# A change to a kernel

A Trainium2 kernel in Tile. Each change is traced through the code before it is run; then its result is given, and at the end why.

## The inputs

From the reference program:

~~~python
D_MODEL = 1024
BATCH = 1
SEQ = 256
DEPTH = 1
MLSTM_HEADS = 4
MLSTM_HEAD_DIM = 256
MLSTM_WIDTH = MLSTM_HEADS * MLSTM_HEAD_DIM
MLSTM_CONV = 4
MLSTM_CHUNK = 64
MOBA_HEADS = 8
MOBA_HEAD_DIM = 128
MOBA_WIDTH = MOBA_HEADS * MOBA_HEAD_DIM
MOBA_BLOCK = 256
MOBA_TOPK = 3
MOBA_Q_CHUNK = 32
NUM_BUCKETS = 32
REL_MAX_DISTANCE = 128
D_FF = 2816
FFN_CONV = 3
ALPHA = (2 * DEPTH) ** 0.25
BETA = (8 * DEPTH) ** -0.25
LN_EPS = 1e-5
SPLIT_SIZES = (MLSTM_WIDTH, MLSTM_WIDTH, MLSTM_WIDTH, MLSTM_WIDTH,
               MLSTM_HEADS, MLSTM_HEADS,
               MOBA_WIDTH, MOBA_WIDTH, MOBA_WIDTH,
               D_MODEL, D_MODEL)
N_IN = 4 * MLSTM_WIDTH + 2 * MLSTM_HEADS + 3 * MOBA_WIDTH + 2 * D_MODEL
MLSTM_V_START = 2 * MLSTM_WIDTH
MLSTM_F_START = 4 * MLSTM_WIDTH + MLSTM_HEADS
MOBA_V_START = 4 * MLSTM_WIDTH + 2 * MLSTM_HEADS + 2 * MOBA_WIDTH
kernel_name = "hybrid_mlstm_moba_convffn_deepnorm"
~~~

The reference program's inputs, by name, type and shape:

~~~text
x: float32 [1, 256, 1024]
w_in: float32 [1, 1024, 9224]
b_in: float32 [1, 9224]
conv_qk: float32 [1, 4, 2048]
mlstm_norm: float32 [1, 1024]
rel_bias: float32 [32, 8]
w_branch_a: float32 [1, 1024, 1024]
w_branch_b: float32 [1, 1024, 1024]
w_out: float32 [1, 1024, 1024]
ln1_g: float32 [1, 1024]
ln1_b: float32 [1, 1024]
w_up: float32 [1, 1024, 5632]
conv_ffn: float32 [1, 3, 5632]
w_down: float32 [1, 2816, 1024]
ln2_g: float32 [1, 1024]
ln2_b: float32 [1, 1024]
~~~

## The kernel

This version passes the check below. Parts that the changes do not touch are left out, as marked.

~~~python
import math
from contextlib import ExitStack
import numpy as np
import concourse.bass as bass
import concourse.tile as tile
from concourse import mybir
from concourse._compat import with_exitstack
F32 = mybir.dt.float32
F32R = mybir.dt.float32r
BF16 = mybir.dt.bfloat16
AF = mybir.ActivationFunctionType
ALU = mybir.AluOpType
PSUM = bass.MemoryType.PSUM
DRAM = bass.MemoryType.DRAM
P = 128
S = 256
D = 1024
KT = D // P
NG = 4
D_FF = 2816
NF = D_FF // P
NB = 32
REL_MAX = 128
ALPHA = 2.0 ** 0.25
EPS = 1e-5
ATT_SCALE = 128.0 ** -0.5
NEG = -1.0e30
LTOE = 384
WCOLS = KT * 264
V_BQM, V_BKM, V_BQB, V_BKB, V_BVB, V_BGA, V_BGB = 0, 8, 16, 24, 32, 40, 48
V_CQK, V_NORM, V_LN1G, V_LN1B, V_CFF = 56, 120, 128, 136, 144
NV = V_CFF + 3 * 2 * NF
O_QM, O_KM, O_VM, O_O, O_I, O_F = 0, 1024, 2048, 3072, 4096, 4100
O_QB, O_KB, O_VB, O_GA, O_GB = 4104, 5128, 6152, 7176, 8200
# ... lines 35 to 47 left out
class Kernel:
    def __init__(self, ctx, tc, wst, wif, xt, x, vec, rows, bif, rel, ident, onehot, sel, out):
        self.ctx, self.tc, self.nc = ctx, tc, tc.nc
        self.wst, self.wif_d, self.xt_d, self.x_d, self.vec_d = wst, wif, xt, x, vec
        self.rows_d, self.bif_d, self.rel_d = rows, bif, rel
        self.ident_d, self.onehot_d, self.sel_d, self.out = ident, onehot, sel, out
        self.order = chunk_order()
        self.raw, self.w, self.extra = {}, {}, {}
    def load(self, s):
        if s >= len(self.order):
            return
        t = self.stream.tile([P, 2048], F32, tag="raw", name=f"raw{s}", bufs=3)
        n = 2 if s == 1 else 1
        w = 2048 // n
        for i in range(n):
            self.nc.sync.dma_start(t[:, i * w:(i + 1) * w], self.wst[s, :, i * w:(i + 1) * w])
        self.raw[s] = t
    def split_into(self, wh, wl, raw):
        self.nc.scalar.copy(wh, raw)
        self.nc.vector.tensor_sub(wl, raw, wh.bitcast(F32))
    def split(self, s):
        if s >= len(self.order) or s in self.w:
            return
        raw = self.raw.pop(s)
        if s in self.extra:
            wh, wl = self.extra.pop(s)
        else:
            wh = self.stream.tile([P, WCOLS], F32R, tag="wh", name=f"wh{s}", bufs=3)
            wl = self.stream.tile([P, WCOLS], F32R, tag="wl", name=f"wl{s}", bufs=3)
        if s == 3:
            vh, vl = (t.rearrange("p (k f) -> p k f", k=KT) for t in (wh, wl))
            vr = raw.rearrange("p (k f) -> p k f", k=KT)
            for i in range(2):
                k = slice(4 * i, 4 * i + 4)
                self.split_into(vh[:, k, 0:256], vl[:, k, 0:256], vr[:, k, :])
            self.split_into(vh[:, :, 256:264], vl[:, :, 256:264], self.wif)
        else:
            for i in range(2):
                c = slice(i * 1024, (i + 1) * 1024)
                self.split_into(wh[:, c], wl[:, c], raw[:, c])
            wh, wl = wh[:, 0:2048], wl[:, 0:2048]
        self.w[s] = (wh, wl)
    def mm3(self, ps, ah, al, bh, bl, start, stop):
        mm = self.nc.tensor.matmul
        mm(ps, ah, bh, start=start, stop=False)
        mm(ps, ah, bl, start=False, stop=False)
        mm(ps, al, bh, start=False, stop=stop)
    def mm_feat(self, s, ps, xh, xl):
        wh, wl = self.w.pop(s)
        wh = wh.rearrange("p (k f) -> p k f", k=KT)
        wl = wl.rearrange("p (k f) -> p k f", k=KT)
        for j in range(2):
            c = slice(j * P, (j + 1) * P)
            for k in range(KT):
                self.mm3(ps[:, j, :], wh[:, k, c], wl[:, k, c], xh[:, k, :], xl[:, k, :], k == 0, k == KT - 1)
    def mm_tok(self, w, ps, xh, xl, toks=(0, 1), kouter=False):
        wh, wl = w
        wh = wh.rearrange("p (k f) -> p k f", k=KT)
        wl = wl.rearrange("p (k f) -> p k f", k=KT)
        todo = [(k, t) for k in range(KT) for t in toks] if kouter else [(k, t) for t in toks for k in range(KT)]
        for k, t in todo:
            c = slice(t * P, (t + 1) * P)
            self.mm3(ps[t], xh[:, k, c], xl[:, k, c], wh[:, k, :], wl[:, k, :], k == 0, k == KT - 1)
    def ps_main(self, name):
        return self.psum.tile([P, 2, 256], F32, tag="mm", name=name, bufs=3)
    def ps_side(self, shape, name):
        return self.psum.tile(shape, F32, tag="sd", name=name, bufs=5)
    def run(self):
        tc, nc, ctx = self.tc, self.nc, self.ctx
        const = ctx.enter_context(tc.tile_pool(name="const", bufs=1))
        self.stream = ctx.enter_context(tc.tile_pool(name="stream", bufs=3))
        self.psum = ctx.enter_context(tc.tile_pool(name="psum", bufs=1, space=PSUM))
        dram = ctx.enter_context(tc.tile_pool(name="dram", bufs=1, space=DRAM))
        self.const = const
        ctx.enter_context(tc.manual_schedule())
        y_cm = tc.tile_pool(name="y", bufs=1, side="right")
        yp = y_cm.__enter__()
        mix_cm = tc.tile_pool(name="mix", bufs=1)
        mp = mix_cm.__enter__()
        self.yp, self.mp = yp, mp
        pre_cm = tc.tile_pool(name="pre", bufs=1)
        self.xp = xp = pre_cm.__enter__()
        warm = xp.tile([P, 512], BF16, name="warm")
# ... lines 131 to 134 left out
        xraw = xp.tile([P, KT, S], F32, tag="xraw", name="xraw")
        xth = mp.tile([P, KT, S], F32R, name="xth")
        xtl = mp.tile([P, KT, S], F32R, name="xtl")
        raw0 = self.stream.tile([P, 2048], F32, tag="raw", name="raw0", bufs=3)
        for i in range(4):
            nc.sync.dma_start(xraw[:, 2 * i:2 * i + 2], self.xt_d[:, 2 * i:2 * i + 2])
            nc.scalar.dma_start(raw0[:, i * 512:(i + 1) * 512], self.wst[0, :, i * 512:(i + 1) * 512])
        self.load(1)
        bo = xp.tile([P, D], F32, name="bo")
        self.bvm = mp.tile([P, D], F32, name="bvm")
        bif = xp.tile([P, 8], F32, name="bif")
        ident = const.tile([P, P], F32, name="ident")
        vec = const.tile([P, NV], F32, name="vec")
        sel = const.tile([4, 4, P], F32, name="sel")
        rel = xp.tile([NB, 8], F32, name="rel")
        onehot = xp.tile([NB, LTOE], F32, name="onehot")
        self.wif = xp.tile([P, KT, 8], F32, name="wif")
        dma = nc.sync.dma_start
        dma(bo, self.rows_d[0:1, :].to_broadcast([P, D]))
        self.load(2)
        dma(self.wif, self.wif_d)
        dma(rel, self.rel_d)
        dma(onehot, self.onehot_d)
        dma(vec, self.vec_d)
        dma(ident, self.ident_d)
        dma(bif, self.bif_d.to_broadcast([P, 8]))
        dma(sel, self.sel_d)
        self.ident, self.vec, self.sel = ident, vec, sel
        wh0 = self.stream.tile([P, WCOLS], F32R, tag="wh", name="wh0", bufs=3)[:, 0:2048]
        wl0 = self.stream.tile([P, WCOLS], F32R, tag="wl", name="wl0", bufs=3)[:, 0:2048]
# ... lines 165 to 177 left out
        sigo = mp.tile([P, 2, D], F32, name="sigo")
        self.sigo = sigo
        self.sg = {"ga": yp.tile([P, KT, S], F32, name="sga"), "gb": yp.tile([P, KT, S], F32, name="sgb")}
        self.yah = yp.tile([P, KT, S], F32R, name="yah")
        self.yal = yp.tile([P, KT, S], F32R, name="yal")
        self.ybh = yp.tile([P, KT, S], F32R, name="ybh")
        self.ybl = yp.tile([P, KT, S], F32R, name="ybl")
        self.hl = {n: (mp.tile([P, 2, S], F32R, name=n + "h"), mp.tile([P, 2, S], F32R, name=n + "l"))
                   for n in ("qm", "km", "qb", "kb", "vb")}
        self.vmh = mp.tile([P, 2, 258], F32R, name="vmh")
        self.vml = mp.tile([P, 2, 258], F32R, name="vml")
        g.memset(self.vmh[:, :, 256:258].bitcast(F32), 1.0)
        g.memset(self.vml[:, :, 256:258].bitcast(F32), 0.0)
        self.cbuf = mp.tile([P, 2, S + 3], F32, name="cbuf")
        g.memset(self.cbuf[:, :, 0:3], 0.0)
        self.cv = {n: mp.tile([P, 2, S], F32, name="cv" + n) for n in ("qm", "km")}
        self.ones4 = xp.tile([4, 2 * S], F32, name="ones4")
        g.memset(self.ones4[:, 0:S], 1.0)
        g.memset(self.ones4[:, S:2 * S], 0.0)
        self.mhalf = const.tile([P, 2], F32, name="mhalf")
        g.memset(self.mhalf, -0.5)
        N = len(self.order)
        self.evac = {}
        self.side_pe = {}
        self.side_elem = {}
# ... lines 203 to 211 left out
        scratch = dram.tile([8, P * LTOE], F32, name="scratch")
        self.scratch = scratch
        att_cm = tc.tile_pool(name="att", bufs=1)
        post_cm = tc.tile_pool(name="post", bufs=1)
        mg_cm = tc.tile_pool(name="merged", bufs=1)
        ffn_cm = tc.tile_pool(name="ffn", bufs=1)
        ahead_cm = tc.tile_pool(name="ahead", bufs=1, side="right")
        first = {k: self.order.index((k, 0)) for k in ("wa", "wo", "up")}
        for s, (kind, i) in enumerate(self.order):
            if s - 1 in self.evac:
                self.evac.pop(s - 1)()
            for f in self.side_elem.pop(s, []):
                f()
            if s == 7:
                pre_cm.__exit__(None, None, None)
                self.open_att(att_cm.__enter__())
            if s == first["wa"]:
                att_cm.__exit__(None, None, None)
                mix_cm.__exit__(None, None, None)
                self.open_post(post_cm.__enter__())
                mg = mg_cm.__enter__()
                self.mgh = mg.tile([P, KT, S], F32R, name="mgh")
                self.mgl = mg.tile([P, KT, S], F32R, name="mgl")
            if s == first["wo"]:
                y_cm.__exit__(None, None, None)
                zp = ahead_cm.__enter__()
                for j in range(2):
                    self.extra[first["up"] + j] = tuple(
                        zp.tile([P, 2048], F32R, name=f"ahead{n}{j}") for n in "hl")
            if s == first["up"]:
                mg_cm.__exit__(None, None, None)
                self.fp = ffn_cm.__enter__()
            self.split(s + 2)
            if s in (first["wo"], first["wo"] + 1):
                self.load(s + 5)
                self.split(s + 4)
            else:
                self.load(s + 5)
            getattr(self, "step_" + kind)(s, i, bo)
            for f in self.side_pe.pop(s, []):
                f()
        self.finish()
        ahead_cm.__exit__(None, None, None)
        ffn_cm.__exit__(None, None, None)
        post_cm.__exit__(None, None, None)
    def open_att(self, ap):
        g = self.nc.gpsimd
        self.ap = ap
        self.pt = [(ap.tile([P, 4, P], F32R, name=f"pth{i}"), ap.tile([P, 4, P], F32R, name=f"ptl{i}"))
                   for i in range(2)]
        for h, l in self.pt:
            g.memset(h[:, 0, :].bitcast(F32), 0.0)
            g.memset(l[:, 0, :].bitcast(F32), 0.0)
        self.load_band(0)
    def load_band(self, g):
        self.toe = self.ap.tile([P, 2, S], F32, tag="toe", name=f"toe{g}", bufs=1)
        src = self.scratch[2 * g:2 * g + 2, 127:127 + P * (LTOE - 1)].rearrange("h (p c) -> p h c", c=LTOE - 1)
        self.nc.gpsimd.dma_start(self.toe, src[:, :, 0:S])
    def step_o(self, s, c, bo):
        nc = self.nc
        ps = [self.ps_main(f"ps_o{c}"), self.ps_side([P, 2, 256], f"ps_o{c}b")]
        ps = [t.rearrange("p a b -> p (a b)") for t in ps]
        n = 264 if c == 3 else 256
        self.mm_tok(self.w.pop(s), [t[:, 0:n] for t in ps], self.xth, self.xtl, kouter=(c < 2))
        if c == 3:
            self.psg = ps
        def evac():
            so = self.sigo[:, :, c * 256:(c + 1) * 256]
            for t in range(2):
                nc.vector.tensor_add(so[:, t, :], ps[t][:, 0:256], bo[:, c * 256:(c + 1) * 256])
            nc.scalar.activation(so, so, AF.Sigmoid)
        self.evac[s] = evac
    def step_conv(self, s, n, g):
        nc = self.nc
        ps = self.ps_main(f"ps_{n}{g}")
        self.mm_feat(s, ps, self.xth, self.xtl)
        vb = (V_BQM if n == "qm" else V_BKM) + 2 * g
        ct = (0 if n == "qm" else 8) + 2 * g
        buf, cv = self.cbuf, self.cv[n]
        vec = self.vec
        def tap(t, j):
            c = V_CQK + t * 16 + ct + j
            return vec[:, c:c + 1]
        def evac():
            for j in range(2):
                nc.scalar.activation(buf[:, j, 3:], ps[:, j, :], AF.Identity, bias=vec[:, vb + j:vb + j + 1])
            for j in range(2):
                nc.vector.tensor_scalar(cv[:, j, :], buf[:, j, 3:], tap(3, j), None, op0=ALU.mult)
            for t in (2, 1, 0):
                for j in range(2):
                    nc.vector.scalar_tensor_tensor(cv[:, j, :], buf[:, j, t:t + S], tap(t, j), cv[:, j, :],
                                                   op0=ALU.mult, op1=ALU.add)
            if n == "km":
                for m in ("qm", "km"):
                    nc.scalar.activation(self.cv[m], self.cv[m], AF.Silu)
                for m in ("qm", "km"):
                    h, l = self.hl[m]
                    nc.scalar.copy(h, self.cv[m])
                    nc.vector.tensor_sub(l, self.cv[m], h.bitcast(F32))
        self.evac[s] = evac
    def step_qm(self, s, g, *a):
        self.step_conv(s, "qm", g)
    def step_km(self, s, g, *a):
        self.step_conv(s, "km", g)
    def step_feat(self, s, n, g, voff):
        nc = self.nc
        ps = self.ps_main(f"ps_{n}{g}")
        self.mm_feat(s, ps, self.xth, self.xtl)
        h, l = self.hl[n]
        def evac():
            for j in range(2):
                b = self.vec[:, voff + 2 * g + j:voff + 2 * g + j + 1]
                nc.scalar.activation(h[:, j, :], ps[:, j, :], AF.Identity, bias=b)
                nc.vector.scalar_tensor_tensor(l[:, j, :], ps[:, j, :], b, h[:, j, :].bitcast(F32),
                                               op0=ALU.add, op1=ALU.subtract)
        self.evac[s] = evac
    def step_qb(self, s, g, *a):
        self.step_feat(s, "qb", g, V_BQB)
    def step_kb(self, s, g, *a):
        self.step_feat(s, "kb", g, V_BKB)
    def step_vm(self, s, g, *a):
        nc = self.nc
        ps = self.ps_main(f"ps_vm{g}")
        self.mm_tok(self.w.pop(s), [ps[:, 0, :], ps[:, 1, :]], self.xth, self.xtl)
        def evac():
            row = self.bvm[:, g * 256:(g + 1) * 256].unsqueeze(1).to_broadcast([P, 2, 256])
            tmp = self.mp.tile([P, 2, 256], F32, tag="vtmp", name=f"vtmp{g}")
            nc.vector.tensor_add(tmp, ps, row)
            nc.scalar.copy(self.vmh[:, :, 0:256], tmp)
            nc.vector.tensor_sub(self.vml[:, :, 0:256], tmp, self.vmh[:, :, 0:256].bitcast(F32))
        self.evac[s] = evac
    def step_vb(self, s, g, *a):
        nc = self.nc
        ps = self.ps_main(f"ps_vb{g}")
        self.mm_tok(self.w.pop(s), [ps[:, 0, :], ps[:, 1, :]], self.xth, self.xtl)
        h, l = self.hl["vb"]
        def evac():
            nc.scalar.copy(h, ps)
            nc.vector.tensor_sub(l, ps, h.bitcast(F32))
        self.evac[s] = evac
    def step_gate(self, s, n, g, voff):
        nc = self.nc
        ps = self.ps_main(f"ps_{n}{g}")
        self.mm_feat(s, ps, self.xth, self.xtl)
        def evac():
            for j in range(2):
                b = self.vec[:, voff + 2 * g + j:voff + 2 * g + j + 1]
                nc.scalar.activation(self.sg[n][:, 2 * g + j, :], ps[:, j, :], AF.Identity, bias=b)
        self.evac[s] = evac
    def step_ga(self, s, g, *a):
        self.step_gate(s, "ga", g, V_BGA)
    def step_gb(self, s, g, *a):
        self.step_gate(s, "gb", g, V_BGB)
    def rel_bias_expand(self, rel, onehot):
        nc = self.nc
        st = {}
        def pe():
            ps = self.ps_side([8, LTOE], "ps_rel")
            nc.tensor.matmul(ps, rel, onehot, start=True, stop=True)
            st["ps"] = ps
        def elem():
            ev = self.xp.tile([8, LTOE], F32, name="ev")
            nc.vector.tensor_scalar(ev, st["ps"], 1.0 / ATT_SCALE, None, op0=ALU.mult)
            nc.vector.memset(ev[:, 256:LTOE], NEG)
            nc.gpsimd.dma_start(self.scratch.rearrange("h (p c) -> h p c", p=P),
                                ev.unsqueeze(1).to_broadcast([8, P, LTOE]))
        self.side_pe.setdefault(0, []).append(pe)
        self.side_elem.setdefault(1, []).append(elem)
    def gates_schedule(self, bif):
        nc, mp = self.nc, self.xp
        st = {}
        v = nc.vector
        def e0():
            gt = mp.tile([P, 2, 8], F32, name="gt")
            for t in range(2):
                v.tensor_add(gt[:, t, :], self.psg[t][:, 256:264], bif)
            st["gt"] = gt
        def p0():
            ps = self.ps_side([4, 2, S], "ps_gt")
            for w in range(2):
                for t in range(2):
                    nc.tensor.transpose(ps[:, w, t * P:(t + 1) * P], st["gt"][:, t, 4 * w:4 * w + 4], self.ident)
            st["ps"] = ps
        def e1():
            ps = st["ps"]
            big = mp.tile([P, KT, S], F32, tag="xraw", name="gates")
            fs, t1, F, G, M, nFM = (big[0:4, k, :] for k in range(6))
            nM = self.mp.tile([4, S], F32, name="g_nM")
            one, zero = self.ones4[:, 0:S], self.ones4[:, S:2 * S]
            v.tensor_copy(fs, ps[:, 1, :])
            v.scalar_tensor_tensor(t1, fs, -1.0, fs, op0=ALU.mult, op1=ALU.min)
            nc.scalar.activation(t1, t1, AF.Exp)
            nc.scalar.activation(t1, t1, AF.Ln, bias=1.0)
            v.scalar_tensor_tensor(fs, fs, 0.0, t1, op0=ALU.min, op1=ALU.subtract)
            v.tensor_tensor_scan(F, one, fs, 0.0, op0=ALU.mult, op1=ALU.add)
            v.tensor_sub(G, ps[:, 0, :], F)
            v.tensor_tensor_scan(M, zero, G, 0.0, op0=ALU.max, op1=ALU.max)
            v.tensor_scalar(nM, M, -1.0, None, op0=ALU.mult)
            v.scalar_tensor_tensor(nFM, F, -1.0, M, op0=ALU.mult, op1=ALU.subtract)
            st.update(G=G, nFM=nFM)
            self.nM = nM
        def p1():
            ps = self.ps_side([P, 2, 2, 4], "ps_gc")
            for w, n in enumerate(("G", "nFM")):
                for t in range(2):
                    nc.tensor.transpose(ps[:, w, t, :], st[n][:, t * P:(t + 1) * P], self.ident[0:4, 0:4])
            st["gc"] = ps
        def e2():
            self.gcol = self.const.tile([P, 2, 4], F32, name="gcol")
            self.floor = self.const.tile([P, 2, 4], F32, name="floor")
            v.tensor_copy(self.gcol, st["gc"][:, 0])
            nc.scalar.activation(self.floor, st["gc"][:, 1], AF.Exp)
        b = self.start_g[0]
        self.side_elem.setdefault(b, []).append(e0)
        self.side_pe.setdefault(b, []).append(p0)
        self.side_elem.setdefault(b + 1, []).append(e1)
        self.side_pe.setdefault(b + 2, []).append(p1)
        self.side_elem.setdefault(b + 3, []).append(e2)
    def group_schedule(self, g):
        nc = self.nc
        v, a = nc.vector, nc.scalar
        st = {}
        b = self.start_g[g]
        def pe_s():
            qh, ql = self.hl["qm"]
            kh, kl = self.hl["km"]
            psw = self.ps_side([P, S], f"psw{g}")
            nc.tensor.matmul(psw, self.sel[:, g, :], self.nM, start=True, stop=True)
            pss = self.ps_side([P, 2, S], f"pss{g}")
            for i, t in enumerate((1, 0)):
                c = slice(t * P, (t + 1) * P)
                for k in range(2):
                    self.mm3(pss[:, i, :], kh[:, k, c], kl[:, k, c], qh[:, k, :], ql[:, k, :], k == 0, k == 1)
            st["psw"], st["pss"] = psw, pss
        def el_s():
            wt = self.ap.tile([P, 3, P], F32, tag="wt", name=f"wt{g}")
# ... lines 448 to 452 left out
            sp = self.ap.tile([P, 3, P], F32, tag="sp", name=f"sp{g}")
            src = st["pss"].rearrange("p t c -> p (t c)")[:, P:]
            v.scalar_tensor_tensor(sp.rearrange("p t c -> p (t c)"), src, 1.0 / 16.0,
                                   wt.rearrange("p t c -> p (t c)"), op0=ALU.mult, op1=ALU.mult)
            sph = self.ap.tile([P, 3, P], F32R, tag="sph", name=f"sph{g}")
            spl = self.ap.tile([P, 3, P], F32R, tag="spl", name=f"spl{g}")
            a.copy(sph, sp)
            v.tensor_sub(spl, sp, sph.bitcast(F32))
            st["sp"] = (sph, spl)
        def pe_n():
            sph, spl = st["sp"]
            n0 = self.ps_side([P, 258], f"psn0_{g}")
            n1 = self.ps_side([P, 258], f"psn1_{g}")
            vh, vl = self.vmh, self.vml
            self.mm3(n0, sph[:, 1, :], spl[:, 1, :], vh[:, 0, :], vl[:, 0, :], True, True)
            self.mm3(n1, sph[:, 2, :], spl[:, 2, :], vh[:, 0, :], vl[:, 0, :], True, False)
            self.mm3(n1, sph[:, 0, :], spl[:, 0, :], vh[:, 1, :], vl[:, 1, :], False, True)
            st["n"] = (n0, n1)
        def el_n1():
            mv = self.ap.tile([P, 2, 2], F32, tag="mv", name=f"mv{g}")
            den = self.ap.tile([P, 2], F32, tag="den", name=f"den{g}")
            scl = self.ap.tile([P, 2], F32, tag="scl", name=f"scl{g}")
            yt = self.ap.tile([P, 2, S], F32, tag="yt", name=f"yt{g}")
            bs = self.ap.tile([P, 2, 6], F32, tag="bs", name=f"bs{g}")
            n = st["n"]
            T = range(2)
# ... lines 479 to 497 left out
        def el_n2():
            yt, scl = st["yt"], st["scl"]
            v.tensor_mul(scl, scl, st["den"])
            for t in range(2):
                a.activation(yt[:, t, :], yt[:, t, :], AF.Copy, scale=scl[:, t:t + 1])
        def pe_y():
            psy = self.ps_side([P, 2, S], f"psy{g}")
            for j in range(2):
                for t in range(2):
                    nc.tensor.transpose(psy[:, j, t * P:(t + 1) * P], st["yt"][:, t, j * P:(j + 1) * P], self.ident)
            st["psy"] = psy
        def el_y():
            for j in range(2):
                c = 2 * g + j
                gain = self.vec[:, V_NORM + c:V_NORM + c + 1]
                a.activation(self.yah[:, c, :], st["psy"][:, j, :], AF.Copy, scale=gain)
                v.scalar_tensor_tensor(self.yal[:, c, :], st["psy"][:, j, :], gain, self.yah[:, c, :].bitcast(F32),
                                       op0=ALU.mult, op1=ALU.subtract)
        def pe_l(i):
            qh, ql = self.hl["qb"]
            kh, kl = self.hl["kb"]
            ps = self.ps_side([P, 2, S], f"psl{g}_{i}")
            for t in range(2):
                c = slice(t * P, (t + 1) * P)
                self.mm3(ps[:, t, :], qh[:, i, c], ql[:, i, c], kh[:, i, :], kl[:, i, :], True, True)
            st["l", i] = ps
        def el_l(i):
            h = 2 * g + i
            ps = st["l", i]
            lg = self.ap.tile([P, 3, P], F32, tag="lg", name=f"lg{h}", bufs=2)
            mx = self.ap.tile([P, 2], F32, tag="mx", name=f"mx{h}", bufs=2)
            sm = self.ap.tile([P, 2], F32, tag="sm", name=f"sm{h}", bufs=2)
            seg = ((lg[:, 0, :], ps[:, 0, 0:P], self.toe[:, i, P:2 * P]),
                   (lg[:, 1:3, :].rearrange("p t c -> p (t c)"), ps[:, 1, :], self.toe[:, i, :]))
            for t, (o, p, tb) in enumerate(seg):
                v.tensor_tensor_reduce(out=o, in0=p, in1=tb, scale=ATT_SCALE, scalar=-3.0e38, op0=ALU.add, op1=ALU.max,
                                       accum_out=mx[:, t:t + 1])
            v.tensor_scalar(mx, mx, -1.0, None, op0=ALU.mult)
            for t, (o, p, tb) in enumerate(seg):
                a.activation(o, o, AF.Exp, bias=mx[:, t:t + 1], accum_out=sm[:, t:t + 1])
            st["p", i] = lg
            st["m", i] = seg, sm
        def el_l2(i):
            seg, sm = st["m", i]
            v.reciprocal(sm, sm)
            for t, (o, p, tb) in enumerate(seg):
                v.tensor_scalar(o, o, sm[:, t:t + 1], None, op0=ALU.mult)
        def pe_t(i):
            ps = self.ps_side([P, 3, P], f"pst{g}_{i}")
            for k in range(3):
                nc.tensor.transpose(ps[:, k, :], st["p", i][:, k, :], self.ident)
            st["t", i] = ps
        def el_t(i):
            th, tl = self.pt[i]
            ps = st["t", i]
            a.copy(th[:, 1:4, :], ps)
            v.tensor_sub(tl[:, 1:4, :], ps, th[:, 1:4, :].bitcast(F32))
        def pe_o():
            ps = self.ps_side([P, 2, S], f"pso{g}")
            vh, vl = self.hl["vb"]
            for i in range(2):
                th, tl = self.pt[i]
                c = slice(i * P, (i + 1) * P)
                self.mm3(ps[:, i, :], vh[:, 0, c], vl[:, 0, c], th[:, 1:3, :], tl[:, 1:3, :], True, False)
                self.mm3(ps[:, i, :], vh[:, 1, c], vl[:, 1, c], th[:, 0::3, :], tl[:, 0::3, :], False, True)
            st["o"] = ps
        def el_o():
            ps = st["o"]
            for i in range(2):
                h = 2 * g + i
                bias = self.vec[:, V_BVB + h:V_BVB + h + 1]
                a.activation(self.ybh[:, h, :], ps[:, i, :], AF.Identity, bias=bias)
                v.scalar_tensor_tensor(self.ybl[:, h, :], ps[:, i, :], bias, self.ybh[:, h, :].bitcast(F32),
                                       op0=ALU.add, op1=ALU.subtract)
        def at(where, k, f):
            where.setdefault(b + k, []).append(f)
        if g:
            at(self.side_elem, 1, lambda: self.load_band(g))
        at(self.side_pe, 4, pe_s)
        at(self.side_pe, 4, lambda: pe_l(0))
        at(self.side_elem, 5, lambda: el_l(0))
        at(self.side_elem, 5, el_s)
        at(self.side_elem, 5, lambda: el_l2(0))
        at(self.side_pe, 5, lambda: pe_l(1))
        at(self.side_pe, 5, pe_n)
        at(self.side_elem, 6, lambda: el_l(1))
        at(self.side_elem, 6, el_n1)
        at(self.side_elem, 6, lambda: el_l2(1))
        at(self.side_pe, 6, lambda: pe_t(0))
# ... lines 587 to 594 left out
    def open_post(self, pp):
        nc = self.nc
        self.pp = pp
        self.xtok = pp.tile([P, 2, D], F32, name="xtok")
        nc.gpsimd.dma_start(self.xtok, self.x_d.rearrange("(t p) d -> p t d", p=P))
        self.load_ln_rows(0)
        self.x1 = pp.tile([P, 2, D], F32, name="x1")
        self.x1h = pp.tile([P, KT, S], F32R, name="x1h")
        self.x1l = pp.tile([P, KT, S], F32R, name="x1l")
    def load_ln_rows(self, i):
        self.lnrow = []
        for j in range(2):
            t = self.pp.tile([P, D], F32, tag=f"lnrow{j}", name=f"lnrow{i}{j}")
            self.nc.gpsimd.dma_start(t, self.rows_d[2 + 2 * i + j:3 + 2 * i + j, :].to_broadcast([P, D]))
            self.lnrow.append(t)
    def step_wa(self, s, c, *a):
        nc = self.nc
        ps = self.ps_main(f"ps_wa{c}")
        self.mm_feat(s, ps, self.yah, self.yal)
        def evac():
            ga = self.sg["ga"][:, 2 * c:2 * c + 2, :]
            nc.scalar.activation(ga, ga, AF.Sigmoid)
            nc.vector.tensor_mul(ga, ps, ga)
        self.evac[s] = evac
    def step_wb(self, s, c, *a):
        nc = self.nc
        ps = self.ps_main(f"ps_wb{c}")
        self.mm_feat(s, ps, self.ybh, self.ybl)
        def evac():
            ga = self.sg["ga"][:, 2 * c:2 * c + 2, :]
            gb = self.sg["gb"][:, 2 * c:2 * c + 2, :]
            h, l = self.mgh[:, 2 * c:2 * c + 2, :], self.mgl[:, 2 * c:2 * c + 2, :]
            nc.scalar.activation(gb, gb, AF.Sigmoid)
            nc.vector.tensor_mul(gb, ps, gb)
            nc.vector.tensor_add(gb, gb, ga)
            nc.scalar.copy(h, gb)
            nc.vector.tensor_sub(l, gb, h.bitcast(F32))
        self.evac[s] = evac
    def step_wo(self, s, c, *a):
# ... lines 634 to 641 left out
        w0 = s - c
        def mm(t, cc):
            self.mm_tok(self.w[w0 + cc], [self.dst[0][cc], self.dst[1][cc]], self.mgh, self.mgl, toks=(t,))
        def pre(t, cols, bank):
            self.ln_part(self.st[t], self.xtok[:, t, :], self.acc[t][bank], cols)
        if c == 0:
            mm(0, 0)
            mm(1, 0)
            self.w.pop(s)
        elif c == 1:
            for cc in (1, 2, 3):
                mm(0, cc)
                if cc == 2:
                    pre(0, (0, 512), 0)
            def evac():
                pre(0, (512, 1024), 1)
                self.ln_scale(self.st[0])
                self.x1_tok(0)
            self.evac[s] = evac
        elif c == 2:
# ... lines 662 to 665 left out
            self.side_pe.setdefault(s, []).append(lambda: self.x1_transpose(0))
            def evac():
                self.x1_split(0)
                pre(1, (0, 512), 0)
                pre(1, (512, 768), 1)
            self.evac[s] = evac
        else:
            mm(1, 3)
            self.w.pop(w0 + 3)
            def evac():
                pre(1, (768, 1024), 2)
                self.ln_scale(self.st[1])
                self.x1_tok(1)
            self.evac[s] = evac
    def ln_tiles(self, name):
        pp = self.pp
        return {"r": pp.tile([P, D], F32, tag="lnr", name="r" + name, bufs=2),
                "bs": pp.tile([P, 3, 6], F32, tag="lnbs", name="bs" + name, bufs=2),
                "mv": pp.tile([P, 2], F32, tag="lnmv", name="mv" + name, bufs=2),
                "rs": pp.tile([P, 1], F32, tag="lnrs", name="rs" + name, bufs=2), "n": 0}
    def ln_part(self, st, res, acc, cols):
        v = self.nc.vector
        c = slice(*cols)
        v.scalar_tensor_tensor(st["r"][:, c], res[:, c], ALPHA, acc, op0=ALU.mult, op1=ALU.add)
        v.bn_stats(st["bs"][:, st["n"], :], st["r"][:, c])
        st["n"] += 1
    def ln_scale(self, st):
        nc, v = self.nc, self.nc.vector
        v.bn_aggr(st["mv"], st["bs"][:, 0:st["n"], :].rearrange("p a b -> p (a b)"))
        v.tensor_scalar(st["rs"], st["mv"][:, 1:2], EPS, None, op0=ALU.add)
        nc.gpsimd.tensor_tensor(st["rs"], st["rs"], self.mhalf[:, 0:1], op=ALU.pow)
    def ln_apply(self, out, st, cols):
        v = self.nc.vector
        for c in cols:
            v.scalar_tensor_tensor(st["r"][:, c], st["r"][:, c], st["mv"][:, 0:1], self.lnrow[0][:, c],
                                   op0=ALU.subtract, op1=ALU.mult)
        for c in cols:
            v.scalar_tensor_tensor(out[:, c], st["r"][:, c], st["rs"], self.lnrow[1][:, c],
                                   op0=ALU.mult, op1=ALU.add)
    def x1_tok(self, t):
        for h in range(2):
            self.ln_apply(self.x1[:, t, :], self.st[t], [slice(h * 512 + q * 256, h * 512 + q * 256 + 256)
                                                         for q in range(2)])
    def x1_transpose(self, t):
        nc = self.nc
        self.pst = []
        for h in range(2):
            ps = self.ps_main(f"ps_t{t}{h}").rearrange("p a b -> p (a b)")
            for k in range(4):
                kk = 4 * h + k
                nc.tensor.transpose(ps[:, k * P:(k + 1) * P], self.x1[:, t, kk * P:(kk + 1) * P], self.ident)
            self.pst.append(ps)
    def x1_split(self, t):
        tk = slice(t * P, (t + 1) * P)
        for h in range(2):
            k = slice(4 * h, 4 * h + 4)
            self.split_into(self.x1h[:, k, tk], self.x1l[:, k, tk], self.pst[h].rearrange("p (a b) -> p a b", a=4))
    def step_up(self, s, i, *a):
        if i == 0:
            self.hid = {}
            self.pt_up = [self.ps_main(f"ps_up{j}") for j in range(2)]
        if i < 2:
            for j in range(2):
                self.mm_tok(self.w[s - i + j], [self.pt_up[j][:, t, :] for t in range(2)], self.x1h, self.x1l,
                            toks=(i,))
            if i == 0:
                def trans():
                    self.x1_transpose(1)
                    self.x1_split(1)
                self.side_pe.setdefault(s, []).append(trans)
                return
            del self.w[s - 1], self.w[s]
            tu = self.fp.tile([P, 2, 2, S], F32, name="tu")
            def evac():
                for j in range(2):
                    self.nc.scalar.copy(tu[:, j], self.pt_up[j])
            def back():
                for j in range(2):
                    ps = self.ps_main(f"ps_upT{j}")
                    for f in range(2):
                        for t in range(2):
                            self.nc.tensor.transpose(ps[:, f, t * P:(t + 1) * P], tu[:, j, t, f * P:(f + 1) * P],
                                                     self.ident)
                    self.pt_up[j] = ps
            self.evac[s] = evac
            self.side_pe.setdefault(s + 1, []).append(back)
            for j in range(2):
                self.side_elem.setdefault(s + 2, []).append(lambda j=j: self.up_evac(j, self.pt_up[j]))
            return
        ps = self.ps_main(f"ps_up{i}")
        self.mm_feat(s, ps, self.x1h, self.x1l)
        if i == 2:
            self.side_elem.setdefault(s + 1, []).append(lambda: self.up_evac(i, ps))
        else:
            self.evac[s] = lambda: self.up_evac(i, ps)
    def up_evac(self, i, ps):
        v, act, pp = self.nc.vector, self.nc.scalar, self.fp
        def tap(t, j):
            c = V_CFF + t * 2 * NF + j * NF + i
            return self.vec[:, c:c + 1]
        cu = pp.tile([P, 2, S], F32, tag="cu", name=f"cu{i}", bufs=2)
        hh = pp.tile([P, S], F32R, tag="hh", name=f"hh{i}", bufs=6)
        hl = pp.tile([P, S], F32R, tag="hlo", name=f"hl{i}", bufs=6)
        for j in range(2):
            act.activation(cu[:, j, :], ps[:, j, :], AF.Copy, scale=tap(2, j))
        for t in (1, 0):
            o = 2 - t
            for j in range(2):
                v.scalar_tensor_tensor(cu[:, j, o:], ps[:, j, :S - o], tap(t, j), cu[:, j, o:],
                                       op0=ALU.mult, op1=ALU.add)
        act.activation(cu[:, 0, :], cu[:, 0, :], AF.Silu)
        v.tensor_mul(cu[:, 0, :], cu[:, 0, :], cu[:, 1, :])
        act.copy(hh, cu[:, 0, :])
        v.tensor_sub(hl, cu[:, 0, :], hh.bitcast(F32))
        self.hid[i] = (hh, hl)
        if i == 5:
            self.load_ln_rows(1)
    def step_dn(self, s, d, *a):
        if d == 0:
            self.st = [self.ln_tiles(f"2_{t}") for t in range(2)]
            a0 = [self.ps_side([P, 512], f"ffn0{h}") for h in range(2)]
            a1 = [self.ps_side([P, 512], "ffn10"), self.ps_side([P, 256], "ffn11"), self.ps_side([P, 256], "ffn12")]
            self.acc = [list(zip(a0, ((0, 512), (512, 1024)))),
                        list(zip(a1, ((0, 512), (512, 768), (768, 1024))))]
        def mm(dd, kk, t, ps, cols):
            w = [x.rearrange("p (k f) -> p k f", k=2)[:, kk, slice(*cols)] for x in self.w[s - d + dd]]
            k = 2 * dd + kk
            hh, hl = (x[:, t * P:(t + 1) * P] for x in self.hid[k])
            self.mm3(ps, hh, hl, w[0], w[1], k == 0, k == NF - 1)
        def part(t, q):
            ps, cols = self.acc[t][q]
            self.ln_part(self.st[t], self.x1[:, t, :], ps, cols)
        n = NF // 2
        if d < n - 2:
            for kk in range(2):
                for t in range(2):
                    for ps, cols in self.acc[t]:
                        mm(d, kk, t, ps, cols)
            self.w.pop(s)
            return
        t = d - (n - 2)
        for ps, cols in self.acc[t]:
            for dd in (n - 2, n - 1):
                for kk in range(2):
                    mm(dd, kk, t, ps, cols)
        if t == 0:
            def evac():
                part(0, 0)
                part(0, 1)
                self.ln_scale(self.st[0])
                self.ln2_out(0)
            self.evac[s] = evac
    def ln2_out(self, t):
        for h in range(2):
            cols = [slice(h * 512 + q * 256, h * 512 + q * 256 + 256) for q in range(2)]
            self.ln_apply(self.st[t]["r"], self.st[t], cols)
            c = slice(h * 512, (h + 1) * 512)
            self.nc.sync.dma_start(self.out[0, t * P:(t + 1) * P, c], self.st[t]["r"][:, c])
    def finish(self):
        for ps, cols in self.acc[1]:
            self.ln_part(self.st[1], self.x1[:, 1, :], ps, cols)
        self.ln_scale(self.st[1])
        self.ln2_out(1)
@with_exitstack
def tile_hybrid_layer(ctx, tc, *args):
    Kernel(ctx, tc, *args).run()
_INS = ["wst", "wif", "xt", "x", "vec", "rows", "bif", "rel", "ident", "onehot", "sel"]
def _buckets(n):
    half = NB // 2
    nf = np.maximum(n, half).astype(np.float32)
    large = half + (np.log(nf / np.float32(half)) / math.log(REL_MAX / half) * (NB - half)).astype(np.int32)
    return np.where(n < half, n, np.minimum(large, NB - 1))
def _layout(w_in, b_in, conv_qk, mlstm_norm, rel_bias, w_branch_a, w_branch_b, w_out, ln1_g, ln1_b, w_up, conv_ffn,
            w_down, ln2_g, ln2_b, x):
    def cols(w, off, n=256):
        return w[:, off:off + n].reshape(KT, P, n).transpose(1, 0, 2).reshape(P, KT * n)
    start = {"o": O_O, "qm": O_QM, "km": O_KM, "vm": O_VM, "qb": O_QB, "kb": O_KB, "vb": O_VB, "ga": O_GA, "gb": O_GB}
    flat = {"wa": w_branch_a, "wb": w_branch_b, "wo": w_out}
    order = chunk_order()
    wst = np.empty((len(order), P, 2048), np.float32)
    up = w_up.reshape(KT, P, 2, NF, P)
# ... lines 847 to 855 left out
    def col(a):
        return a.reshape(-1, P).T
    vec = np.concatenate(
        [col(b_in[o:o + D]) for o in (O_QM, O_KM, O_QB, O_KB, O_VB, O_GA, O_GB)]
        + [col(conv_qk), col(mlstm_norm), col(ln1_g), col(ln1_b), col(conv_ffn)], axis=1)
    rows = np.stack([b_in[O_O:O_O + D], b_in[O_VM:O_VM + D], ln1_g, ln1_b, ln2_g, ln2_b])
    dist = 255 - np.arange(LTOE)
    onehot = ((np.arange(NB)[:, None] == _buckets(np.maximum(dist, 0))[None, :]) & (dist >= 0)[None, :])
    sel = np.broadcast_to(np.eye(4, dtype=np.float32)[:, :, None], (4, 4, P))
# ... lines 865 to 877 left out
def kernel(**inputs):
# ... lines 879 to 885 left out
    for name in _INS:
        a = np.ascontiguousarray(lay[name])
        arrays[f"in_{name}_dram"] = a
        args.append(nc.dram_tensor(f"in_{name}_dram", a.shape, mybir.dt.from_np(a.dtype), kind="ExternalInput").ap())
    args.append(nc.dram_tensor("out_0_dram", (1, S, D), F32, kind="ExternalOutput").ap())
# ... lines 891 to 895 left out
~~~

## The check

Each version is built for the chip and then run in the instruction-level simulator with its race detector on. The run must end, and the outputs must be finite and agree with the reference within bounds. A version can fail by a data race, a semaphore race, a deadlock, NaN or inf, wrong values, a read of memory that it has not written, or a refusal by the build. The simulator fills memory that was never written with NaN and refuses most reads of bytes that still belong to an earlier tile. Tile gives a tile its slot at its first write; tiles of one tag take their slots in the order in which the code first writes them, while other ready work may be reordered; a deadlock over slots is found when the kernel is built.

## Change 1, to the kernel above

~~~diff
--- before.py
+++ after.py
@@ -66,8 +66,11 @@
         self.nc.scalar.copy(wh, raw)
         self.nc.vector.tensor_sub(wl, raw, wh.bitcast(F32))
     def split(self, s):
+        for f in self.split_parts(s):
+            f()
+    def split_parts(self, s):
         if s >= len(self.order) or s in self.w:
-            return
+            return []
         raw = self.raw.pop(s)
         if s in self.extra:
             wh, wl = self.extra.pop(s)
@@ -77,16 +80,13 @@
         if s == 3:
             vh, vl = (t.rearrange("p (k f) -> p k f", k=KT) for t in (wh, wl))
             vr = raw.rearrange("p (k f) -> p k f", k=KT)
-            for i in range(2):
-                k = slice(4 * i, 4 * i + 4)
-                self.split_into(vh[:, k, 0:256], vl[:, k, 0:256], vr[:, k, :])
-            self.split_into(vh[:, :, 256:264], vl[:, :, 256:264], self.wif)
+            cuts = [(t[:, 4 * i:4 * i + 4, 0:256] for t in (vh, vl, vr)) for i in range(2)]
+            cuts.append((vh[:, :, 256:264], vl[:, :, 256:264], self.wif))
         else:
-            for i in range(2):
-                c = slice(i * 1024, (i + 1) * 1024)
-                self.split_into(wh[:, c], wl[:, c], raw[:, c])
             wh, wl = wh[:, 0:2048], wl[:, 0:2048]
+            cuts = [(t[:, i * 1024:(i + 1) * 1024] for t in (wh, wl, raw)) for i in range(2)]
         self.w[s] = (wh, wl)
+        return [lambda c=c: self.split_into(*c) for c in cuts]
     def mm3(self, ps, ah, al, bh, bl, start, stop):
         mm = self.nc.tensor.matmul
         mm(ps, ah, bh, start=start, stop=False)
@@ -138,8 +138,7 @@
         raw0 = self.stream.tile([P, 2048], F32, tag="raw", name="raw0", bufs=3)
         for i in range(4):
             nc.sync.dma_start(xraw[:, 2 * i:2 * i + 2], self.xt_d[:, 2 * i:2 * i + 2])
-            nc.scalar.dma_start(raw0[:, i * 512:(i + 1) * 512], self.wst[0, :, i * 512:(i + 1) * 512])
-        self.load(1)
+            nc.sync.dma_start(raw0[:, i * 512:(i + 1) * 512], self.wst[0, :, i * 512:(i + 1) * 512])
         bo = xp.tile([P, D], F32, name="bo")
         self.bvm = mp.tile([P, D], F32, name="bvm")
         bif = xp.tile([P, 8], F32, name="bif")
@@ -150,15 +149,14 @@
         onehot = xp.tile([NB, LTOE], F32, name="onehot")
         self.wif = xp.tile([P, KT, 8], F32, name="wif")
         dma = nc.sync.dma_start
+        self.load(1)
+        self.load(2)
         dma(bo, self.rows_d[0:1, :].to_broadcast([P, D]))
-        self.load(2)
         dma(self.wif, self.wif_d)
-        dma(rel, self.rel_d)
-        dma(onehot, self.onehot_d)
-        dma(vec, self.vec_d)
-        dma(ident, self.ident_d)
         dma(bif, self.bif_d.to_broadcast([P, 8]))
-        dma(sel, self.sel_d)
+        for t, d in ((ident, self.ident_d), (vec, self.vec_d), (rel, self.rel_d), (onehot, self.onehot_d),
+                     (sel, self.sel_d)):
+            nc.gpsimd.dma_start(t, d)
         self.ident, self.vec, self.sel = ident, vec, sel
         wh0 = self.stream.tile([P, WCOLS], F32R, tag="wh", name="wh0", bufs=3)[:, 0:2048]
         wl0 = self.stream.tile([P, WCOLS], F32R, tag="wl", name="wl0", bufs=3)[:, 0:2048]
@@ -218,14 +216,11 @@
         ahead_cm = tc.tile_pool(name="ahead", bufs=1, side="right")
         first = {k: self.order.index((k, 0)) for k in ("wa", "wo", "up")}
         for s, (kind, i) in enumerate(self.order):
-            if s - 1 in self.evac:
-                self.evac.pop(s - 1)()
-            for f in self.side_elem.pop(s, []):
-                f()
             if s == 7:
                 pre_cm.__exit__(None, None, None)
                 self.open_att(att_cm.__enter__())
             if s == first["wa"]:
+                self.elem_work(s)
                 att_cm.__exit__(None, None, None)
                 mix_cm.__exit__(None, None, None)
                 self.open_post(post_cm.__enter__())
@@ -233,27 +228,41 @@
                 self.mgh = mg.tile([P, KT, S], F32R, name="mgh")
                 self.mgl = mg.tile([P, KT, S], F32R, name="mgl")
             if s == first["wo"]:
+                self.elem_work(s)
                 y_cm.__exit__(None, None, None)
                 zp = ahead_cm.__enter__()
                 for j in range(2):
                     self.extra[first["up"] + j] = tuple(
                         zp.tile([P, 2048], F32R, name=f"ahead{n}{j}") for n in "hl")
             if s == first["up"]:
+                self.elem_work(s)
                 mg_cm.__exit__(None, None, None)
                 self.fp = ffn_cm.__enter__()
-            self.split(s + 2)
+            late = s == first["up"]
+            self.elem_work(s, [] if late else self.split_parts(s + 2))
+            self.load(s + 5)
             if s in (first["wo"], first["wo"] + 1):
-                self.load(s + 5)
                 self.split(s + 4)
-            else:
-                self.load(s + 5)
             getattr(self, "step_" + kind)(s, i, bo)
             for f in self.side_pe.pop(s, []):
                 f()
+            if late:
+                self.split(s + 2)
         self.finish()
         ahead_cm.__exit__(None, None, None)
         ffn_cm.__exit__(None, None, None)
         post_cm.__exit__(None, None, None)
+    def elem_work(self, s, split=()):
+        work = self.evac.pop(s - 1, [])
+        work = (list(work) if isinstance(work, (list, tuple)) else [work]) + self.side_elem.pop(s, [])
+        split = list(split)
+        cut = (len(work) + 1) // 2
+        for i, f in enumerate(work):
+            f()
+            if i + 1 == cut and split:
+                split.pop(0)()
+        for f in split:
+            f()
     def open_att(self, ap):
         g = self.nc.gpsimd
         self.ap = ap
@@ -292,7 +301,7 @@
         def tap(t, j):
             c = V_CQK + t * 16 + ct + j
             return vec[:, c:c + 1]
-        def evac():
+        def taps():
             for j in range(2):
                 nc.scalar.activation(buf[:, j, 3:], ps[:, j, :], AF.Identity, bias=vec[:, vb + j:vb + j + 1])
             for j in range(2):
@@ -301,14 +310,12 @@
                 for j in range(2):
                     nc.vector.scalar_tensor_tensor(cv[:, j, :], buf[:, j, t:t + S], tap(t, j), cv[:, j, :],
                                                    op0=ALU.mult, op1=ALU.add)
-            if n == "km":
-                for m in ("qm", "km"):
-                    nc.scalar.activation(self.cv[m], self.cv[m], AF.Silu)
-                for m in ("qm", "km"):
-                    h, l = self.hl[m]
-                    nc.scalar.copy(h, self.cv[m])
-                    nc.vector.tensor_sub(l, self.cv[m], h.bitcast(F32))
-        self.evac[s] = evac
+        def act():
+            for m in ("qm", "km"):
+                nc.scalar.activation(self.cv[m], self.cv[m], AF.Silu)
+            for m in ("qm", "km"):
+                self.split_into(*self.hl[m], self.cv[m])
+        self.evac[s] = [taps, act] if n == "km" else [taps]
     def step_qm(self, s, g, *a):
         self.step_conv(s, "qm", g)
     def step_km(self, s, g, *a):
@@ -375,8 +382,8 @@
             nc.vector.memset(ev[:, 256:LTOE], NEG)
             nc.gpsimd.dma_start(self.scratch.rearrange("h (p c) -> h p c", p=P),
                                 ev.unsqueeze(1).to_broadcast([8, P, LTOE]))
-        self.side_pe.setdefault(0, []).append(pe)
-        self.side_elem.setdefault(1, []).append(elem)
+        self.side_pe.setdefault(3, []).append(pe)
+        self.side_elem.setdefault(4, []).append(elem)
     def gates_schedule(self, bif):
         nc, mp = self.nc, self.xp
         st = {}
@@ -454,6 +461,9 @@
             src = st["pss"].rearrange("p t c -> p (t c)")[:, P:]
             v.scalar_tensor_tensor(sp.rearrange("p t c -> p (t c)"), src, 1.0 / 16.0,
                                    wt.rearrange("p t c -> p (t c)"), op0=ALU.mult, op1=ALU.mult)
+            st["spf"] = sp
+        def el_s2():
+            sp = st["spf"]
             sph = self.ap.tile([P, 3, P], F32R, tag="sph", name=f"sph{g}")
             spl = self.ap.tile([P, 3, P], F32R, tag="spl", name=f"spl{g}")
             a.copy(sph, sp)
@@ -577,6 +587,7 @@
         at(self.side_pe, 4, lambda: pe_l(0))
         at(self.side_elem, 5, lambda: el_l(0))
         at(self.side_elem, 5, el_s)
+        at(self.side_elem, 5, el_s2)
         at(self.side_elem, 5, lambda: el_l2(0))
         at(self.side_pe, 5, lambda: pe_l(1))
         at(self.side_pe, 5, pe_n)
@@ -645,9 +656,7 @@
         def pre(t, cols, bank):
             self.ln_part(self.st[t], self.xtok[:, t, :], self.acc[t][bank], cols)
         if c == 0:
-            mm(0, 0)
-            mm(1, 0)
-            self.w.pop(s)
+            self.mm_tok(self.w.pop(s), [self.dst[0][0], self.dst[1][0]], self.mgh, self.mgl, kouter=True)
         elif c == 1:
             for cc in (1, 2, 3):
                 mm(0, cc)
@@ -723,7 +732,7 @@
     def step_up(self, s, i, *a):
         if i == 0:
             self.hid = {}
-            self.pt_up = [self.ps_main(f"ps_up{j}") for j in range(2)]
+            self.pt_up = [self.ps_side([P, 2, S], f"ps_up{j}") for j in range(2)]
         if i < 2:
             for j in range(2):
                 self.mm_tok(self.w[s - i + j], [self.pt_up[j][:, t, :] for t in range(2)], self.x1h, self.x1l,
@@ -749,37 +758,42 @@
                     self.pt_up[j] = ps
             self.evac[s] = evac
             self.side_pe.setdefault(s + 1, []).append(back)
-            for j in range(2):
-                self.side_elem.setdefault(s + 2, []).append(lambda j=j: self.up_evac(j, self.pt_up[j]))
+            self.up_parts = [self.up_evac(j, lambda j=j: self.pt_up[j]) for j in range(2)]
             return
         ps = self.ps_main(f"ps_up{i}")
         self.mm_feat(s, ps, self.x1h, self.x1l)
+        parts = self.up_evac(i, lambda: ps)
         if i == 2:
-            self.side_elem.setdefault(s + 1, []).append(lambda: self.up_evac(i, ps))
-        else:
-            self.evac[s] = lambda: self.up_evac(i, ps)
-    def up_evac(self, i, ps):
+            (a0, b0), (a1, b1) = self.up_parts
+            parts = [a0, a1, b0, parts[0], b1, parts[1]]
+        self.evac[s] = parts
+    def up_evac(self, i, get_ps):
         v, act, pp = self.nc.vector, self.nc.scalar, self.fp
+        st = {}
         def tap(t, j):
             c = V_CFF + t * 2 * NF + j * NF + i
             return self.vec[:, c:c + 1]
-        cu = pp.tile([P, 2, S], F32, tag="cu", name=f"cu{i}", bufs=2)
-        hh = pp.tile([P, S], F32R, tag="hh", name=f"hh{i}", bufs=6)
-        hl = pp.tile([P, S], F32R, tag="hlo", name=f"hl{i}", bufs=6)
-        for j in range(2):
-            act.activation(cu[:, j, :], ps[:, j, :], AF.Copy, scale=tap(2, j))
-        for t in (1, 0):
-            o = 2 - t
+        def conv():
+            ps = get_ps()
+            cu = st["cu"] = pp.tile([P, 2, S], F32, tag="cu", name=f"cu{i}", bufs=3)
             for j in range(2):
-                v.scalar_tensor_tensor(cu[:, j, o:], ps[:, j, :S - o], tap(t, j), cu[:, j, o:],
-                                       op0=ALU.mult, op1=ALU.add)
-        act.activation(cu[:, 0, :], cu[:, 0, :], AF.Silu)
-        v.tensor_mul(cu[:, 0, :], cu[:, 0, :], cu[:, 1, :])
-        act.copy(hh, cu[:, 0, :])
-        v.tensor_sub(hl, cu[:, 0, :], hh.bitcast(F32))
-        self.hid[i] = (hh, hl)
-        if i == 5:
-            self.load_ln_rows(1)
+                act.activation(cu[:, j, :], ps[:, j, :], AF.Copy, scale=tap(2, j))
+            for t in (1, 0):
+                o = 2 - t
+                for j in range(2):
+                    v.scalar_tensor_tensor(cu[:, j, o:], ps[:, j, :S - o], tap(t, j), cu[:, j, o:],
+                                           op0=ALU.mult, op1=ALU.add)
+            act.activation(cu[:, 0, :], cu[:, 0, :], AF.Silu)
+        def gate():
+            cu = st["cu"]
+            hh = pp.tile([P, S], F32R, tag="hh", name=f"hh{i}", bufs=6)
+            hl = pp.tile([P, S], F32R, tag="hlo", name=f"hl{i}", bufs=6)
+            v.tensor_mul(cu[:, 0, :], cu[:, 0, :], cu[:, 1, :])
+            self.split_into(hh, hl, cu[:, 0, :])
+            self.hid[i] = (hh, hl)
+            if i == 5:
+                self.load_ln_rows(1)
+        return [conv, gate]
     def step_dn(self, s, d, *a):
         if d == 0:
             self.st = [self.ln_tiles(f"2_{t}") for t in range(2)]
@@ -804,10 +818,10 @@
             self.w.pop(s)
             return
         t = d - (n - 2)
-        for ps, cols in self.acc[t]:
-            for dd in (n - 2, n - 1):
-                for kk in range(2):
-                    mm(dd, kk, t, ps, cols)
+        ks = [(dd, kk) for dd in (n - 2, n - 1) for kk in range(2)]
+        banks = self.acc[t]
+        for k, q in [(k, q) for k in ks for q in banks] if t == 0 else [(k, q) for q in banks for k in ks]:
+            mm(*k, t, *q)
         if t == 0:
             def evac():
                 part(0, 0)
~~~

### Trace

1. The diff in order.
 - `split` now runs the closures returned by `split_parts`. These touch tags `wh` and `wl` (F32R, three slots each), `raw` and `self.extra`. The column halves are now generators held in `cuts`.
 - `raw0` pieces move from the scalar queue to sync. Loads of slabs 1 and 2 come after the tile declarations. Five constants move to the gpsimd queue.
 - The main loop: `elem_work` merges evacuations, side work and split closures. It runs before each pool exit at `wa`, `wo` and `up`, and the split at `up` is late.
 - `step_conv` now files `[taps, act]` in `self.evac[s]` for `km` and `[taps]` for `qm`. The rel-bias work moves from steps 0/1 to 3/4.
 - `el_s` is cut into `el_s` and `el_s2`.
 - `step_wo` c == 0 uses `kouter=True`. `ps_up0`/`ps_up1` move from tag `mm` to `sd`.
 - `up_evac` becomes `[conv, gate]`, and tag `cu` has three slots.
 - The first tail part of `step_dn` interleaves its banks.

2. Generators in `split_parts`. The general branch is `cuts = [(t[:, i * 1024:(i + 1) * 1024] for t in (wh, wl, raw)) for i in range(2)]`. The parentheses make a generator expression, not a tuple. Python evaluates only its outermost iterable, `(wh, wl, raw)`, at creation. The element expression `t[:, i * 1024:(i + 1) * 1024]` is evaluated when the generator is consumed. Is `i` fixed at that point? It is a variable of the enclosing list comprehension, shared by both generators as a closure.

3. By hand for `split(2)`.
 - Trip i=0 makes generator A with nothing sliced. Trip i=1 makes generator B. The comprehension ends with i = 1.
 - `return [lambda c=c: self.split_into(*c) for c in cuts]` binds `c` to each generator object; it does not consume it.
 - Closure 0 runs `split_into(*A)` later: the slices are `wh[:, 1024:2048]`, `wl[:, 1024:2048]`, `raw[:, 1024:2048]`.
 - Closure 1 runs `split_into(*B)`: the same slices again, with i = 1.
 - The default `c=c` protects only `c`, not `i`. Columns 0 to 1023 of `wh` and `wl` get no write from either closure.

4. Does another line write those columns? `wh, wl = wh[:, 0:2048], wl[:, 0:2048]` only narrows the view, made before `cuts`. The former loop computed `c = slice(i * 1024, (i + 1) * 1024)` and used it inside the same trip; it is gone. `split` also goes through `split_parts`, so running the closures at once does not help: the whole list exists before the first `f()`. Slab 0 has its own `wh0`/`wl0`, whose writes are in left-out lines, so it is not counted either way.

5. The s == 3 branch: `cuts = [(t[:, 4 * i:4 * i + 4, 0:256] for t in (vh, vl, vr)) for i in range(2)]`. Both generators again yield i = 1, which is k 4 to 7. The appended gate tuple is a real tuple and writes `[:, :, 256:264]` for all k. So k 0 to 3, columns 0 to 255 of slab 3, are unwritten.

6. The consumer. `mm_tok` views `wh` as `p (k f)` with k = 8, f = 256. At k = 0 it takes `wh[:, 0, :]`, columns 0 to 255; k 0 to 3 cover exactly 0 to 1023. For `mm_feat` the first product is `wh[:, 0, 0:128]`, also in the hole. `step_dn` views 2 × 1024, so kk = 0 is the hole. Every slab built by `split_parts` is read in its unwritten half.

7. What lies in those bytes? The `wh` tag has three slots. Slabs 0, 1 and 2 take fresh slots of the `stream` pool, which is opened before the loop and stays open to the end, so the hole of slab 2 is memory that nothing has written. Slab 3 takes the slot of slab 0, whose low columns belong to an earlier tile. Step 2 is certain to reach the first kind: at s = 0 the loop runs `split_parts(2)`, and the step of slab 2 multiplies by it. How slab 1 is split is left out (lines 165 to 177); if it goes through `split`, it fails one step sooner. The tile does get a slot, because its upper half is written, so the build has a placed tile to read.

8. Moved constant loads. Who writes `vec`, `ident`, `rel`, `onehot`, `sel` before use? Each gets `nc.gpsimd.dma_start(t, d)` ahead of the loop, and Tile adds the waits. The skill says DMAs from SP and Pool share the same 16 DMA engines; neither queue changes the destination. Closed by the loop line.

9. Rel-bias move: `pe` at step 3, `elem` at 4. `ev` sits in `pre`, which exits at s == 7. The scratch is read by `load_band(0)` inside `open_att` at 7, after the write at 4. However, the loop now calls `elem_work` after the s == 7 exit, so work filed for step 7 comes after the pool closes. Gate work uses `xp` tiles at `start_g[0]` to +2; that value is in unseen lines, so nothing is concluded.

10. `elem_work` twice in a step: at `first["wa"]` the first call pops both entries, so the second finds `[]` and only runs the split. At `up` the split is late, and slab `up`+2 is read two steps on. Closed by the `pop` calls.

11. `up_evac` order: `[a0, a1, b0, parts[0], b1, parts[1]]` first-writes `cu0`, `cu1`, then `cu2` with three slots, and `gate` 0 precedes `conv` 2. `get_ps` reads `self.pt_up[j]` after `back` replaced it. Each gate writes `hid[i]`. No slot cycle appears.

12. `step_dn` with t == 0: ks outer, banks inner; each bank still gets its four k pairs in ascending order, and stop falls at k = NF - 1. `step_wo` with `kouter` writes `self.dst[0][0]` and `self.dst[1][0]`, whose tiles are in unseen lines. The Trainium skill says a second `first_mm` in one bank × quadrant clears the other group's bits, which matters only if the two share a bank; the `t`-indexed `self.acc[t]` suggests they do not.

13. Weighing. The late-bound `i` is certain on every schedule and is met in the first steps, before any rel-bias, up-projection or tail change matters. The first matmul over a slab from `split_parts` would take its stationary or moving operand from SBUF bytes that were never written. NaN spreading onward would be the consequence of that same read. The forecast is a failure as a read of unwritten memory.

Verdict before the run: it reads memory that it has not written, or goes out of bounds (chance of passing: 3 in 100).

### Result

The version read memory that it had not written, or went out of bounds.

~~~text
RuntimeError: Attempt to read data for sbuf tensor wh1_142 (id: 25) accessed memory that's uninitialized
~~~

## Trying a fix

Steps 2 to 7 of the trace hold the fault. The message's `wh1_142` is the `wh` tile of slab 1, likely filled through `split` in left-out lines. Both `cuts` comprehensions, the s == 3 one included, must slice while `i` still has its own value.

~~~diff
--- before.py
+++ after.py
@@ -81,9 +81,9 @@
             vh, vl = (t.rearrange("p (k f) -> p k f", k=KT) for t in (wh, wl))
             vr = raw.rearrange("p (k f) -> p k f", k=KT)
-            cuts = [(t[:, 4 * i:4 * i + 4, 0:256] for t in (vh, vl, vr)) for i in range(2)]
+            cuts = [tuple(t[:, 4 * i:4 * i + 4, 0:256] for t in (vh, vl, vr)) for i in range(2)]
             cuts.append((vh[:, :, 256:264], vl[:, :, 256:264], self.wif))
         else:
             wh, wl = wh[:, 0:2048], wl[:, 0:2048]
-            cuts = [(t[:, i * 1024:(i + 1) * 1024] for t in (wh, wl, raw)) for i in range(2)]
+            cuts = [tuple(t[:, i * 1024:(i + 1) * 1024] for t in (wh, wl, raw)) for i in range(2)]
         self.w[s] = (wh, wl)
         return [lambda c=c: self.split_into(*c) for c in cuts]
~~~

`tuple` consumes each generator at once, so the two closures cover columns 0 to 1023 and 1024 to 2047, and k 0 to 3 and 4 to 7 for slab 3. No tile, slot or pool is added, and the failing version had already been built, so space and slot order should hold. The remaining risk is a fault in the moved work, such as the late split at `up` or the pool exit at s == 7, that the early stop hid. Chance of passing: 90 in 100.

The patched version passed the check.

The run confirms that both halves of each slab are now written and that nothing else in the change fails this check; the patched version was not run on a chip. The patch cures the fault, adds no ordering and gives up no part of the change. The two changed lines were tested together only, so neither is proven alone.

## Why change 1 failed

The rule that decides is Python's late binding, visible in the code; the refusal is the checker's. A generator expression takes its slices only when it is unpacked, and `lambda c=c` pins the generator object, not `i`. In the kernel before the change, `c = slice(...)` was computed and used within one trip.

A chip would be harmed too (not run): half of each such weight slab would never reach the matmul, whatever the bytes held.

The trace in hindsight. Steps 2 and 3 decided it and hold; step 5 gives the same slip for slab 3. That slab keeps its full width of 8 × 264, so step 6's f = 256 does not cover it; its hole is the one that step 5 gives.

Step 7 left slab 1 open because its split is in left-out lines ("if it goes through `split`, it fails one step sooner"). The tile name in the message, with a patch that changes only `split_parts` and passes, bears out that it does. Step 9 stopped at the unseen `start_g`, and step 12 guessed about the banks of `self.dst` from "the `t`-indexed `self.acc[t]`"; the patched version keeps both pieces of code and passed, so neither makes the check fail.

To carry over. When immediate work in a loop is turned into deferred closures, check that every loop variable whose value of that trip the closure needs is evaluated before the loop moves on: a default such as `c=c` does not freeze names inside a generator that `c` holds.
